# A change to a kernel

A Trainium2 kernel in Tile for eight cores. Each change is traced through the code before it is run; then its result is given, and at the end why.

## The inputs

From the reference program:

~~~python
D_MODEL = 1024
BATCH = 1
SEQ = 256
DEPTH = 2
PLE_DIM = 256
D_FF = 2752
M_HEADS = 4
M_HEAD_DIM = 256
M_WIDTH = M_HEADS * M_HEAD_DIM
M_CHUNK = 64
CONV_K = 4
A_Q_HEADS = 16
A_KV_HEADS = 4
A_HEAD_DIM = 64
A_GROUP = A_Q_HEADS // A_KV_HEADS
A_WIDTH = A_Q_HEADS * A_HEAD_DIM
A_KV_WIDTH = A_KV_HEADS * A_HEAD_DIM
WINDOW = 128
A_BLOCK = 128
EPS = 1e-6
N_IN = 4 * M_WIDTH + 2 * M_HEADS + A_WIDTH + 2 * A_KV_WIDTH + 2 * D_MODEL
kernel_name = "hybrid_mlstm_swa_macaron_ple"
_drawn_inputs = setup_float32
def setup_float32(seed: int = 0) -> dict:
    key = jax.random.key(0)
    ks = jax.random.split(key, 32)
    def w(k, fan_in, fan_out, scale=1.0):
        return jax.random.normal(k, (DEPTH, fan_in, fan_out), jnp.float32) * (scale * fan_in ** -0.5)
    def gain(k, n):
        return 1.0 + 0.05 * jax.random.normal(k, (DEPTH, n), jnp.float32)
    f_bias = jnp.linspace(3.0, 6.0, M_HEADS, dtype=jnp.float32)[None, :] + 0.1 * jax.random.normal(ks[10], (DEPTH, M_HEADS), jnp.float32)
    return {
        "x": jax.random.normal(ks[0], (BATCH, SEQ, D_MODEL), jnp.float32),
        "p": jax.random.normal(ks[1], (DEPTH, BATCH, SEQ, PLE_DIM), jnp.float32),
        "ffn1_norm": gain(ks[2], D_MODEL),
        "ffn1_w_gate": w(ks[3], D_MODEL, D_FF),
        "ffn1_w_up": w(ks[4], D_MODEL, D_FF),
        "ffn1_w_down": w(ks[5], D_FF, D_MODEL, 0.5),
        "mix_norm": gain(ks[6], D_MODEL),
        "w_in": w(ks[7], D_MODEL, N_IN),
        "m_conv_w": jax.random.normal(ks[8], (DEPTH, CONV_K, 2 * M_WIDTH), jnp.float32) * (CONV_K ** -0.5),
        "m_conv_b": 0.02 * jax.random.normal(ks[9], (DEPTH, 2 * M_WIDTH), jnp.float32),
        "m_igate_b": 0.1 * jax.random.normal(ks[11], (DEPTH, M_HEADS), jnp.float32),
        "m_fgate_b": f_bias,
        "m_out_norm": gain(ks[12], M_WIDTH),
        "a_q_norm": gain(ks[13], A_HEAD_DIM),
        "a_k_norm": gain(ks[14], A_HEAD_DIM),
        "a_sinks": 0.5 * jax.random.normal(ks[15], (DEPTH, A_Q_HEADS), jnp.float32),
        "w_branch_m": w(ks[16], M_WIDTH, D_MODEL),
        "w_branch_a": w(ks[17], A_WIDTH, D_MODEL),
        "w_out": w(ks[18], D_MODEL, D_MODEL, 0.5),
        "ffn2_norm": gain(ks[19], D_MODEL),
        "ffn2_w_gate": w(ks[20], D_MODEL, D_FF),
        "ffn2_w_up": w(ks[21], D_MODEL, D_FF),
        "ffn2_w_down": w(ks[22], D_FF, D_MODEL, 0.5),
        "ple_norm": gain(ks[23], D_MODEL),
        "ple_gate_w": w(ks[24], D_MODEL, D_MODEL),
        "ple_proj_w": w(ks[25], PLE_DIM, D_MODEL, 0.5),
    }
def setup_float32(seed=0):
    import zlib
    import numpy as np
    out = dict(_drawn_inputs(seed))
    spreads = {}
    factors = {'ffn1_norm': 3.786,
     'mix_norm': 3.174,
     'm_conv_b': 46.192,
     'm_igate_b': 200.0,
     'm_out_norm': 5.676,
     'a_q_norm': 8.0,
     'a_k_norm': 8.0,
     'a_sinks': 56.852,
     'ffn2_norm': 4.157,
     'ple_norm': 37.663}
    for name, (base, spread) in spreads.items():
        noise = np.random.default_rng([zlib.crc32(name.encode()), seed]).standard_normal(out[name].shape)
        drawn = base * np.exp(spread * noise) if base else spread * noise
        out[name] = __import__('jax').numpy.asarray(drawn.astype(out[name].dtype))
    for name, factor in factors.items():
        out[name] = (out[name] * factor).astype(out[name].dtype)
    return out
def setup_inputs():
    return {k: jnp.asarray(v).astype(jnp.bfloat16) for k, v in setup_float32(0).items()}
~~~

## The kernel

This version passes the check below. Parts that the changes do not touch are left out, as marked.

~~~python
import math
import concourse.bass as bass
from concourse import mybir
BF = mybir.dt.bfloat16
HF = mybir.dt.float16
F32 = mybir.dt.float32
AF = mybir.ActivationFunctionType
ALU = mybir.AluOpType
AX = mybir.AxisListType
GROUP = [list(range(8))]
ALL = ("core_a", "core_b", "hbm")
PAIR = ("core_a", "core_b")
P = 128
T = 256
KC = 8
EPS = 1e-6
HALF = (slice(0, 128), slice(128, 256))
def input_shard_spec():
    return {
        "ffn1_w_gate": (None, None, ALL),
        "ffn1_w_up": (None, None, ALL),
        "ffn1_w_down": (None, ALL, None),
# ... lines 23 to 38 left out
def kernel(tc, ins, outs):
    nc = tc.nc
    pid = nc.sync.partition_id()
    head = nc.sync.snap(pid // 2)
    with (
        tc.sbuf_pool(name="const", bufs=1) as cp,
        tc.sbuf_pool(name="wts", bufs=1) as wp,
        tc.sbuf_pool(name="exch", bufs=1) as xp,
        tc.sbuf_pool(name="work", bufs=2) as kp,
        tc.psum_pool(name="ps", bufs=1) as pp,
    ):
        Kernel(tc, nc, ins, outs, pid, head, cp, wp, xp, kp, pp).run()
class Kernel:
    def __init__(self, tc, nc, ins, outs, pid, head, cp, wp, xp, kp, pp):
        self.tc, self.nc, self.ins, self.outs = tc, nc, ins, outs
        self.pid, self.head = pid, head
        self.cp, self.wp, self.xp, self.kp, self.pp = cp, wp, xp, kp, pp
    def const(self, name, shape, dt):
        return self.cp.tile(shape, dt, name=name, tag=name)
    def work(self, name, shape, dt, bufs=2):
        if name in ("it", "ft", "ab", "lf", "nm"):
            return self.kp.tile(shape, dt, name=name, tag="rowf", bufs=3)
        if name in ("am", "d2", "hm", "ma", "mm", "tp", "pls", "t1", "gz"):
            return self.kp.tile(shape, dt, name=name, tag="f32", bufs=4)
        if name in ("hb", "ho"):
            return self.kp.tile(shape, dt, name=name, tag={"hb": "hg", "ho": "sq"}[name], bufs=2)
        if name in ("aqk", "ar", "tg", "asq", "qn", "act", "hmb", "ha", "mg", "e2"):
            bufs = 1
        return self.kp.tile(shape, dt, name=name, tag=name, bufs=bufs)
    def psA(self, name, dt=F32, shape=None):
        return self.pp.tile(shape or [P, 512], dt, name=name, tag="A", bufs=4)
    def psB(self, name, dt=F32, shape=None):
        return self.pp.tile(shape or [P, 512], dt, name=name, tag="B", bufs=3)
    def psS(self, name, dt=F32, shape=None):
        return self.pp.tile(shape or [P, 512], dt, name=name, tag="S", bufs=1)
    def run(self):
        nc, tc = self.nc, self.tc
        self.h = self.const("hres", [P, T], F32)
        self.last = None
        self.load_x()
        self.plan()
        self.need("f1", 0)
        self.need("mixif", 0)
        self.need("mixaqk", 0)
        self.small_params()
        self.consts()
        self.pend = []
        self.sem_i = self.hi = self.ai = 0
        self.shared = {}
        with tc.collective(replica_groups=GROUP, shared_outs=self.exchange_tiles(), sems=54) as cc:
            self.cc = cc
            eng = mybir.EngineType
            guard = tc.manual_schedule(engines={eng.PE, eng.Activation, eng.DVE, eng.Pool})
            guard.__enter__()
            self.first_input()
            self.masks()
            for L in range(2):
                self.ffn(L, "f1", 2 + L)
                self.mix(L, 4 + L)
                self.ffn(L, "f2", 6 + L)
                self.ple(L, 1 if L == 0 else None)
            guard.__exit__(None, None, None)
    def table(self, name):
        self.nc.scalar.preload_act_table_set({"silu": "silu_and_others", "ln": "natural_log_exp_and_others"}[name])
    def mm(self, *a, **k):
        self.last = self.nc.tensor.matmul(*a, **k)
        return self.last
    def warm(self, n):
        if n <= 0:
            return
        pw = self.psS("wm")
        for _ in range(n):
            self.nc.tensor.matmul(pw[:], self.wz[:, 0:P], self.wz[:], start=True, stop=True)
    def emit(self, gate):
        key, cost, fn = self.queue.pop(0)
        d = fn()
        if gate is not None:
            self.tc.add_manual_dep(d.ins, gate.ins.name, mybir.DependencyInfo(mybir.DependencyClass.Sync, mybir.DependencyReason.DATA), reason="weight load pacing")
        return cost
    def pump(self, us):
        self.credit = min(self.credit + us, 2.0)
        while self.queue and self.credit > 0.5 * self.queue[0][1]:
            self.credit -= self.emit(self.last)
    def need(self, nm, L):
        while any(q[0] == (nm, L) for q in self.queue):
            self.emit(self.last)
        return self.W[{"mix": "mix", "pps": "ple"}.get(nm[:3], nm), L]
    def plan(self):
        nc, ins = self.nc, self.ins
        pid, head = self.pid, self.head
        self.W, self.queue, self.credit = {}, [], 0.0
        W = self.W
        def lazy(key, name, shape, bufs=2):
            def get():
                d = W.setdefault(key, {})
                if name not in d:
                    d[name] = self.wtile(name, shape, bufs)
                return d[name]
            return get
        def add(key, cost, out, src):
            self.queue.append((key, cost, lambda: nc.sync.dma_start(out=out(), in_=src())))
        def ffn(L, nm, key):
            key = (key, L)
            wg, wu, wd = lazy(key, "wg", [P, KC, 344]), lazy(key, "wu", [P, KC, 344]), lazy(key, "wd", [P, 3, 1024])
            for t, n in ((wg, "_w_gate"), (wu, "_w_up")):
                for k in (0, 4):
                    add(key, 1.0, lambda t=t, k=k: t()[:, k : k + 4, :], lambda n=n, k=k: ins[nm + n][L].rearrange("(k p) f -> p k f", p=P)[:, k : k + 4, :])
            d = ins[nm + "_w_down"]
            for m in range(2):
                add(key, 0.75, lambda m=m: wd()[:, m, :], lambda m=m: d[L, m * P : (m + 1) * P, :])
            add(key, 0.5, lambda: wd()[0:88, 2, :], lambda: d[L, 256:344, :])
# ... lines 150 to 152 left out
            def sub(n):
                return ("mix" + n, L)
            def sl(s, t, c0, off, n, cost, ks=(0, 8)):
                add(sub(s), cost, lambda: t()[:, ks[0] : ks[1], c0 : c0 + n], lambda: win[L, :, bass.ds(off, n)].rearrange("(k p) f -> p k f", p=P)[:, ks[0] : ks[1], :])
# ... lines 157 to 177 left out
        def ple(L):
            key = ("ple", L)
            wg, wp, pn = lazy(key, "wpg", [P, KC, P]), lazy(key, "wpp", [P, 2, P]), lazy(key, "pn", [P, 2, T])
            kp = ("pps", L)
            add(kp, 0.4, lambda: pn()[:], lambda: ins["p"][L, 0].rearrange("(a p) f -> p a f", p=P))
            add(kp, 0.4, lambda: wp()[:], lambda: ins["ple_proj_w"][L].rearrange("(k p) f -> p k f", p=P))
            return lambda: add(key, 1.4, lambda: wg()[:], lambda: ins["ple_gate_w"][L].rearrange("(k p) f -> p k f", p=P))
        for L in range(2):
# ... lines 186 to 190 left out
    def share(self, L, name, shape, dt, init=None, bufs=1):
        key = (L, name)
        if key not in self.shared:
            t = self.work(name, shape, dt, bufs=bufs)
            if init is not None:
                init(t)
            self.shared[key] = t
        return self.shared[key]
    def consts(self):
# ... lines 200 to 203 left out
        self.ident = self.const("ident", [P, P], BF)
        nc.gpsimd.memset(self.ident[:], 1.0)
        nc.gpsimd.affine_select(self.ident[:], self.ident[:], pattern=[[-1, P]], compare_op=ALU.is_equal, fill=0.0, base=0, channel_multiplier=1)
        nc.vector.tensor_copy(self.identf[:], self.ident[:])
        self.identh = self.const("identh", [P, P], HF)
        nc.vector.tensor_copy(self.identh[:], self.ident[:])
        self.ones = self.const("ones", [P, P], BF)
        nc.vector.memset(self.ones[:], 1.0)
        self.inv_d = self.const("inv_d", [8, 1], BF)
        nc.vector.memset(self.inv_d[:], 1.0 / 1024)
# ... lines 214 to 228 left out
        nc.vector.memset(self.lneps[:], math.log(EPS))
        self.onerow = self.const("onerow", [1, T], F32)
        nc.vector.memset(self.onerow[:], 1.0)
        self.mone = self.const("mone", [1, P], F32)
        nc.vector.memset(self.mone[:], -1.0)
        self.onerowb = self.const("onerowb", [1, P], BF)
        nc.vector.memset(self.onerowb[:], 1.0)
    def masks(self):
        nc = self.nc
        self.maskT = self.const("maskT", [P, 1, P], F32)
        nc.gpsimd.memset(self.maskT[:], 0.0)
        nc.gpsimd.affine_select(self.maskT[:], self.maskT[:], pattern=[[0, 1], [1, P]], compare_op=ALU.is_ge, fill=-1e30, base=0, channel_multiplier=-1)
        self.maskA = self.const("maskA", [P, 2, 2, P], F32)
        nc.gpsimd.memset(self.maskA[:], 0.0)
        nc.gpsimd.affine_select(self.maskA[:, :, 0, :], self.maskA[:, :, 0, :], pattern=[[0, 2], [1, P]], compare_op=ALU.is_gt, fill=-1e30, base=0, channel_multiplier=-1)
        nc.gpsimd.affine_select(self.maskA[:, :, 1, :], self.maskA[:, :, 1, :], pattern=[[0, 2], [-1, P]], compare_op=ALU.is_ge, fill=-1e30, base=0, channel_multiplier=1)
    def exchange_tiles(self):
        xp = self.xp
        n = 3
        self.hT = [xp.tile([P, KC, T], HF, name=f"hT{i}", tag=f"hT{i}") for i in range(n)]
        self.st = [xp.tile([8, T], BF, name=f"st{i}", tag=f"st{i}") for i in range(n)]
        self.a2a = [xp.tile([P, KC, T], HF, name=f"a2a{i}", tag=f"a2a{i}") for i in range(2)]
        self.hmG = xp.tile([P, KC, T], HF, name="hmG", tag="hmG")
        self.haG = xp.tile([P, KC, T], HF, name="haG", tag="haG")
        self.mgG = xp.tile([P, KC, T], HF, name="mgG", tag="mgG")
        self.outG = xp.tile([P, 2, KC, P], BF, name="outG", tag="outG")
        return [t[:] for t in [*self.hT, *self.st, *self.a2a, self.hmG, self.haG, self.mgG, self.outG]]
    def sem(self):
        s = self.cc.sems[self.sem_i]
        self.sem_i += 1
        return s
    def gather(self, dst, src, pat="R p f -> S p R f", **kw):
        s = self.sem()
        kw = kw or {"repeat": pat}
        inc = self.cc.remote_dma_broadcast_einops(dst, src, remote_sem=s, **kw)
        self.cc.wait_inc(s, inc, acquire=[dst])
    def load_x(self):
        nc = self.nc
        x = self.ins["x"]
        self.xa = self.kp.tile([P, 2, 1024], BF, name="xa", tag="dn", bufs=1)
        for a in range(2):
            nc.sync.dma_start(out=self.xa[:, a, :], in_=x[0, a * P : (a + 1) * P, :])
        self.xo = self.const("xo", [P, 2, P], BF)
        self.prow = self.const("prow", [10, P], BF)
        self.frow = self.const("frow", [8, P], BF)
        ins = self.ins
        nc.scalar.dma_start(out=self.frow[:], in_=ins["ffn1_norm"][0].rearrange("(k p) -> k p", p=P))
        self.crow = self.const("crow", [10, 512], BF)
    def small_params(self):
        nc, ins = self.nc, self.ins
        nc.sync.dma_start(out=self.prow[0:2, :], in_=ins["ffn1_norm"][:, bass.ds(self.pid * P, P)])
        nc.sync.dma_start(out=self.xo[:], in_=ins["x"][0, :, bass.ds(self.pid * P, P)].rearrange("(a p) f -> p a f", p=P))
        for o in range(2):
            nc.sync.dma_start(out=self.crow[0:8, o * 256 : (o + 1) * 256], in_=ins["m_conv_w"][:, :, bass.ds(self.head * 256 + o * 1024, 256)].rearrange("l j c -> (l j) c"))
            nc.sync.dma_start(out=self.crow[8:10, o * 256 : (o + 1) * 256], in_=ins["m_conv_b"][:, bass.ds(self.head * 256 + o * 1024, 256)])
    def first_input(self):
# ... lines 285 to 292 left out
        junk = self.kp.tile([P, 1024], BF, name="junk", tag="sc", bufs=2)
# ... lines 294 to 305 left out
    def param_loads(self):
        nc, ins = self.nc, self.ins
        for i, n in enumerate(("mix_norm", "ffn2_norm", "ple_norm", "m_out_norm")):
            nc.scalar.dma_start(out=self.prow[2 + 2 * i : 4 + 2 * i, :], in_=ins[n][:, :])
        self.arow = self.const("arow", [4, P], BF)
        for i, n in enumerate(("a_q_norm", "a_k_norm")):
            nc.scalar.dma_start(out=self.arow[2 * i : 2 * i + 2, 0:64], in_=ins[n][:, :])
        self.sinkb = self.const("sink_b", [P, 4], BF)
        nc.scalar.dma_start(out=self.sinkb[:], in_=ins["a_sinks"][:, :].flatten()[None, :].to_broadcast([P, 4]))
        self.gbb = self.const("gb_b", [1, 4], BF)
        nc.scalar.dma_start(out=self.gbb[:, 0:2], in_=ins["m_igate_b"][:, :].rearrange("l o -> o l"))
        nc.scalar.dma_start(out=self.gbb[:, 2:4], in_=ins["m_fgate_b"][:, :].rearrange("l o -> o l"))
    def conv_params(self):
# ... lines 319 to 321 left out
        pw = self.psS("pgp", BF, [P, 16])
        nc.tensor.transpose(pw[:, 0:10], self.prow[:], self.ident[0:10, 0:10])
        nc.tensor.transpose(pw[:, 10:14], self.arow[:], self.ident[0:4, 0:4])
        nc.vector.tensor_copy(self.gp[:], pw[:, 0:10])
        self.ga = self.const("ga", [P, 4], F32)
        nc.vector.tensor_copy(self.ga[:], pw[:, 10:14])
        self.gph = self.const("gph", [P, 8], F32)
        nc.vector.tensor_scalar(self.gph[:], self.gp[:, 0:8], 0.5, None, ALU.mult)
        self.g_mo = self.const("g_mo", [P, 2], F32)
        nc.vector.tensor_scalar(self.g_mo[:], self.gp[:, 8:10], 0.5, None, ALU.mult)
        self.g_aqm = self.const("g_aqm", [P, 2, 2], F32)
        nc.vector.memset(self.g_aqm[:], 0.0)
        for e in range(2):
            es = slice(e * 64, (e + 1) * 64)
            nc.vector.tensor_copy(self.g_aqm[es, :, e], self.ga[es, 0:2])
        self.g_ak = self.ga[:, 2:4]
        self.sink = self.const("sink", [P, 4], F32)
        nc.vector.tensor_copy(self.sink[:], self.sinkb[:])
        self.gb = self.const("gb", [1, 4], F32)
        nc.vector.tensor_copy(self.gb[:], self.gbb[:])
        self.cwp = self.const("cwp", [P, 4, 10], F32)
        pc = self.psS("pcw", BF, [P, 4, 16])
        for i in range(4):
            nc.tensor.transpose(pc[:, i, 0:10], self.crow[:, i * P : (i + 1) * P], self.ident[0:10, 0:10])
        nc.vector.tensor_copy(self.cwp[:], pc[:, :, 0:10])
        pt = self.psS("pt", BF, [P, T])
        for a in range(2):
            nc.tensor.transpose(pt[:, a * P : (a + 1) * P], self.xo[:, a, :], self.ident[:])
        nc.vector.tensor_copy(self.h[:], pt[:])
    def conv_diag(self, L):
        nc = self.nc
        dg = self.wp.tile([P, 4, 4, P], BF, name="dg", tag="dg", bufs=1)
        for i in range(4):
            for j in range(4):
                nc.vector.tensor_scalar(dg[:, i, j, :], self.ident[:], self.cwp[:, i, 4 * L + j : 4 * L + j + 1], None, ALU.mult)
        return dg
    def wtile(self, name, shape, bufs):
        return self.wp.tile(shape, BF, name=name, tag=name, bufs=bufs)
    def pre_h(self, gi):
        if gi is None:
            return None
        hgp = self.work("hgp", [P, T], F32, bufs=1)
        self.nc.vector.tensor_scalar(hgp[:], self.h[:], self.gp[:, gi : gi + 1], None, ALU.mult)
        return hgp
    def send_h(self, x, src, hgp, gi):
        nc = self.nc
        ts = HALF[x]
        i = self.hi % 3
        hg = self.work("hg", [P, P], HF)
        nc.vector.scalar_tensor_tensor(hg[:], src, self.gph[:, gi : gi + 1], hgp[:, ts], ALU.mult, ALU.add)
        self.gather(self.hT[i][:, :, ts], hg[:])
        nc.vector.scalar_tensor_tensor(self.h[:, ts], src, 0.5, self.h[:, ts], ALU.mult, ALU.add)
        sq = self.work("sq", [P, P], BF)
        nc.scalar.activation(sq[:], self.h[:, ts], AF.Square)
        self.hi += x
        return sq
    def send_st(self, x, sq):
        nc = self.nc
        ts = HALF[x]
        i = (self.hi - x) % 3
        ps = self.psS("pst", F32, [1, P])
        nc.tensor.matmul(ps[:], self.ones[:, 0:1], sq[:], start=True, stop=True)
        row = self.work("row", [1, P], BF)
        nc.scalar.activation(row[:], ps[:], AF.Copy)
        self.gather(self.st[i][:, ts], row[:], pat="R p f -> S (R p) f")
    def defer(self, x, sq):
        self.pend.append((x, sq))
    def flush(self):
        for x, sq in self.pend:
            self.send_st(x, sq)
        self.pend = []
    def recv(self):
        i = (self.hi - 1) % 3
        return self.hT[i], self.st[i]
    def rstd_col(self, x, st):
        nc = self.nc
        rcol = self.work("rcol", [P, 1], F32, bufs=4)
        vc = self.work("vc", [P, 1], F32)
        if st is None:
            nc.vector.tensor_scalar(vc[:], self.xms[:, x : x + 1], EPS, None, ALU.add)
        else:
            ps = self.psS("pcol", F32, [P, 1])
            self.mm(ps[:], st[:, HALF[x]], self.inv_d[:], start=True, stop=True)
            nc.vector.tensor_scalar(vc[:], ps[:], EPS, None, ALU.add)
        nc.gpsimd.tensor_tensor(rcol[:], vc[:], self.nhalf[:, 0:1], ALU.pow)
        return rcol
    def rstd_row(self, x, rcol, R):
        pr = self.psS("pr", F32, [P, P])
        self.mm(pr[:], rcol[:].to_broadcast([P, P]), self.identf[:], start=True, stop=True)
        self.nc.scalar.activation(R[:, HALF[x]], pr[:], AF.Copy)
    def ffn(self, L, nm, gnext):
        nc = self.nc
        w = self.need(nm, L)
        wg, wu, wd = w["wg"], w["wu"], w["wd"]
        if (nm, L) == ("f1", 0):
            hT, st = self.xT, None
        else:
            hT, st = self.recv()
        a2a = self.a2a[self.ai % 2]
        self.ai += 1
        act = self.work("act", [P, 3, T], HF)
        R = self.work("R", [P, T], F32, 1)
        def pgu(x, m, pg, slot, mid=None):
            mw = 128 if m < 2 else 88
            for u, wt in enumerate((wg, wu)):
                for k in range(KC):
                    self.mm(pg[0:mw, slot, u, :], wt[:, k, m * P : m * P + mw], hT[:, k, HALF[x]], start=(k == 0), stop=(k == 7))
                    if k == 0 and u == 0 and (x == 0 or (nm, L) != ("f1", 0)):
                        self.pump(1.35)
                self.flush()
        def evict(x, m0, n, mw, pg):
            ts = HALF[x]
            rb = R[0:mw, ts][:, None, :].to_broadcast([mw, n, P])
            t1 = self.work("t1", [P, 2, P], F32)
            nc.vector.tensor_tensor(t1[0:mw, 0:n, :], pg[0:mw, 0:n, 0, :], rb, ALU.mult)
            sg = self.work("sg", [P, 2, P], HF)
            nc.scalar.activation(sg[0:mw, 0:n, :], t1[0:mw, 0:n, :], AF.Silu)
            t2 = self.work("t2", [P, 2, P], HF)
            nc.vector.tensor_tensor(t2[0:mw, 0:n, :], pg[0:mw, 0:n, 1, :], rb, ALU.mult)
            nc.vector.tensor_tensor(act[0:mw, m0 : m0 + n, ts], sg[0:mw, 0:n, :], t2[0:mw, 0:n, :], ALU.mult)
        for x in range(2):
            pg = self.psB("pgu", F32, [P, 2, 2, P])
            pgu(x, 0, pg, 0)
            rcol = self.rstd_col(x, st)
            pgu(x, 1, pg, 1)
            self.rstd_row(x, rcol, R)
            evict(x, 0, 2, P, pg)
            pg = self.psB("pgu", F32, [P, 2, 2, P])
            pgu(x, 2, pg, 0)
            evict(x, 2, 1, 88, pg)
        dn = self.work("dn", [P, 2, KC, P], HF, 1)
        for x in range(2):
            ts = HALF[x]
            pd = [self.psA(f"pd{i}", F32, [P, 4, P]) for i in range(2)]
            for m in range(3):
                mw = 128 if m < 2 else 88
                for c in range(KC):
                    self.mm(pd[c // 4][:, c % 4, :], wd[0:mw, m, c * P : (c + 1) * P], act[0:mw, m, ts], start=(m == 0 and c % 4 == 0), stop=(m == 2), skip_group_check=True)
            nc.vector.tensor_copy(dn[:, x, 0:4, :], pd[0][:])
            nc.scalar.activation(dn[:, x, 4:8, :], pd[1][:], AF.Copy)
            self.gather(a2a[:, :, ts], dn[:, x], rearrange="R p S f -> S p R f")
        if (nm, L) == ("f1", 0):
            self.conv_params()
        hgp = self.pre_h(gnext)
        if nm == "f1":
            self.table("ln")
            self.prep_mix(L)
        self.warm(2)
        self.hop("po", lambda x, k: (self.ident[:], a2a[:, k, HALF[x]]), hgp, gnext)
    def hop(self, name, operands, hgp, gnext):
        sq = None
        for x in range(2):
            po = self.psB(name, F32, [P, P])
            for k in range(KC):
                lhs, rhs = operands(x, k)
                self.mm(po[:], lhs, rhs, start=(k == 0), stop=(k == 7))
            sq = self.send_h(x, po[:], hgp, gnext)
            if x == 0:
                self.warm(3)
                self.send_st(0, sq)
        self.defer(1, sq)
    def prep_mix(self, L):
        nc = self.nc
        self.need("mixif", L)
        w = self.need("mixaqk", L)
        w["if"] = self.wtile("wif", [P, KC, 33], 2)
        head = nc.gpsimd.snap(nc.gpsimd.partition_id() // 2)
        nc.gpsimd.memset(w["if"][:], 0.0)
        for i in range(2):
            nc.gpsimd.tensor_copy(w["if"][:, :, 32 * i : 32 * i + 1], w["wifr"][:, :, bass.ds(head + 4 * i, 1)])
        nc.gpsimd.tensor_copy(w["waqk"][:, :, 192:256], w["waqk"][:, :, 128:192])
    def mix(self, L, gnext):
        nc = self.nc
        hT, st = self.recv()
        w = self.need("mixaqk", L)
        Ls = slice(L, L + 1)
        W = lambda n, s, d, b=2: self.work(n, s, d, bufs=b)
# ... lines 499 to 502 left out
        kn = W("kn", [P, T], HF, 1)
        rB = W("rB", [1, T], F32, 1)
        rC = W("rC", [1, T], F32, 1)
        rG = W("rG", [1, T], F32, 1)
        cc = W("ccol", [P, 2], F32, 1)
        dg = self.conv_diag(L)
        hgp = self.pre_h(gnext)
        paq = self.psB("paq", F32, [P, 2, T])
        for x in range(2):
            for i in range(2):
                for k in range(KC):
                    self.mm(paq[:, i, HALF[x]], w["waqk"][:, k, i * P : (i + 1) * P], hT[:, k, HALF[x]], start=(k == 0), stop=(k == 7))
                    if k == 0:
                        self.pump(0.8)
                self.flush()
        asq = W("asq", [P, 2, T], BF)
        nc.scalar.activation(asq[:], paq[:], AF.Square)
        pR = self.psS("pR", F32, [P, T])
        self.mm(pR[:], self.inv8[:], st[:], start=True, stop=True)
        R = W("R", [P, T], F32, 1)
        nc.scalar.activation(R[:], pR[:], AF.Ln, bias=self.epsc[:])
        nc.scalar.activation(R[:], R[:], AF.Exp, scale=-0.5)
        pif = self.psB("pif", F32, [33, T])
        for k in range(KC):
            self.mm(pif[:], w["if"][:, k, :], hT[:, k, :], start=(k == 0), stop=(k == 7))
            if k == 0:
                self.pump(1.0)
        ift = W("ift", [33, T], F32, 1)
        nc.vector.tensor_tensor(ift[:], pif[:], R[0:33], ALU.mult)
        ft = W("ft", [1, T], F32)
        nc.vector.tensor_scalar(ft[:], ift[32:33, :], self.gb[:, 2 + L : 3 + L], None, ALU.add)
        pss = self.psA("pss", F32, [P, 2, T])
        for i in range(2):
            self.mm(pss[:, i, :], self.eps8[:], st[:], start=(i == 0), stop=False, skip_group_check=True)
        for i in range(2):
            self.mm(pss[:, i, :], self.blk[:], asq[:, i, :], start=False, stop=True, skip_group_check=True)
        pcol = self.psS("pcol", F32, [P, 2])
        for a in range(2):
            self.mm(pcol[:, a : a + 1], st[:, HALF[a]], self.inv_d[:], start=True, stop=True)
        ar = W("ar", [P, 2, T], F32)
        nc.scalar.activation(ar[:], pss[:], AF.Ln, bias=self.eps2[:])
        nc.scalar.activation(ar[:], ar[:], AF.Exp, scale=-0.5)
        ab = W("ab", [1, T], F32)
        nc.scalar.activation(ab[:], ft[:], AF.Abs)
        nc.scalar.activation(ab[:], ab[:], AF.Exp, scale=-1.0)
        nc.scalar.activation(ab[:], ab[:], AF.Ln, bias=1.0)
        rcol = W("rcol2", [P, 2], F32)
        nc.scalar.activation(rcol[:], pcol[:], AF.Ln, bias=self.epsc[:])
        nc.scalar.activation(rcol[:], rcol[:], AF.Exp, scale=-0.5)
        qn = W("qn", [P, 2, T], HF)
        nc.vector.scalar_tensor_tensor(kn[:], paq[:, 1, :], self.g_ak[:, Ls], ar[:, 1, :], ALU.mult, ALU.mult)
        for e in range(2):
            nc.vector.scalar_tensor_tensor(qn[:, e, :], paq[:, 0, :], self.g_aqm[:, L, e : e + 1], ar[:, 0, :], ALU.mult, ALU.mult)
        lf = W("lf", [1, T], F32)
        nc.vector.scalar_tensor_tensor(lf[:], ft[:], 0.0, ab[:], ALU.min, ALU.subtract)
        nc.vector.tensor_tensor_scan(rB[:], self.onerow[:], lf[:], 0.0, ALU.mult, ALU.add)
        self.need("mixv", L)
        for a in range(2):
            pv = self.psB("pv", F32, [P, 320])
            for k in range(KC):
                self.mm(pv[:], hT[:, k, HALF[a]], w["wv"][:, k, :], start=(k == 0), stop=(k == 7))
                if k == 0:
                    self.pump(2.0)
            nc.scalar.activation(v[:, a, :], pv[:], AF.Copy, scale=rcol[:, a : a + 1])
        pscs = []
        for a in range(2):
            psc = self.psA("psc", F32, [P, 2, (a + 1) * P])
            pscs.append(psc)
            for e in range(2):
                self.mm(psc[:, e, :], qn[:, e, HALF[a]], kn[:, 0 : (a + 1) * P], start=True, stop=True)
        scs = {}
        def soft(a):
            nk = a + 1
            sc = W("sc", [P, 2, nk * P], F32)
            mk = self.maskA[:, :, 2 - nk : 2, :].rearrange("p e n k -> p e (n k)")
            nc.vector.scalar_tensor_tensor(sc[:], pscs[a][:], 0.125, mk, ALU.mult, ALU.add)
            mx = W("mx", [P, 2], F32)
            nc.vector.tensor_reduce(mx[:], sc[:], AX.X, ALU.max)
            snk = self.sink[:, 2 * L : 2 * L + 2]
            nc.vector.tensor_tensor(mx[:], mx[:], snk, ALU.max)
            nmx = W("nmx", [P, 2], F32)
            nc.vector.tensor_scalar(nmx[:], mx[:], -1.0, None, ALU.mult)
            es_ = W("es_", [P, 2], F32)
            nc.vector.tensor_tensor(es_[:], snk, mx[:], ALU.subtract)
            pe = W("pe", [P, 2, nk * P], F32)
            rs = W("rs", [P, 2], F32)
            for e in range(2):
                nc.scalar.activation(pe[:, e, :], sc[:, e, :], AF.Exp, bias=nmx[:, e : e + 1], accum_out=rs[:, e : e + 1])
            nc.scalar.activation(es_[:], es_[:], AF.Exp)
            scs[a] = (nk, pe, rs, es_)
        pTs = {}
        def probs(a):
            nk, pe, rs, es_ = scs[a]
            nc.vector.tensor_tensor(rs[:], rs[:], es_[:], ALU.add)
            nc.vector.reciprocal(rs[:], rs[:])
            pb = W("pb", [P, 2, nk * P], HF)
            for e in range(2):
                nc.vector.tensor_scalar(pb[:, e, :], pe[:, e, :], rs[:, e : e + 1], None, ALU.mult)
            ptp = self.psS("ptp", HF, [P, 2, 2, P])
            for e in range(2):
                for n in range(nk):
                    nc.tensor.transpose(ptp[:, e, n, :], pb[:, e, n * P : (n + 1) * P], self.identh[:])
            pT = W("pT", [P, 2, 2, P], HF)
            nc.vector.tensor_copy(pT[:, :, 0:nk, :], ptp[:, :, 0:nk, :])
            pTs[a] = (nk, pT)
        pzs = {}
        def qmm(i):
            pz = pzs[i] = self.psB("pz", F32, [P, T])
            for k in range(KC):
                self.mm(pz[:], w["wqk"][:, k, i * P : (i + 1) * P], hT[:, k, :], start=(k == 0), stop=(k == 7))
                if k == 0:
                    self.pump(1.5)
        def zev(i):
            nc.vector.tensor_tensor(z[:, i, 3 : 3 + T], pzs[i][:], R[:], ALU.mult)
        gz = W("gz3", [P, 3, T], HF, 1)
        tg = W("tg", [P, 3, T], HF)
        def gmm(i):
            pg = self.psB("pg3", F32, [P, T])
            for k in range(KC):
                self.mm(pg[:], w["wgt"][:, k, i * P : (i + 1) * P], hT[:, k, :], start=(k == 0), stop=(k == 7))
                if k == 0 and i == 0:
                    self.pump(1.0)
            nc.vector.tensor_tensor(gz[:, i, :], pg[:], R[:], ALU.mult)
        self.need("mixqk", L)
        qmm(0)
        soft(0)
        nc.vector.scalar_tensor_tensor(rC[:], ift[0:1, :], self.gb[:, Ls], rB[:], ALU.add, ALU.subtract)
        nc.vector.tensor_tensor_scan(rG[:], self.onerow[:], rC[:], 0.0, ALU.mult, ALU.max)
        qmm(1)
        pG = self.psA("pG")
        self.mm(pG[:, 0:T], self.mone[:], rG[:], start=True, stop=True)
        pc = self.psS("pc", F32, [P, 2])
        for a in range(2):
            self.mm(pc[:, a : a + 1], rC[:, HALF[a]], self.onerow[:, 0:1], start=True, stop=True)
        soft(1)
        zev(0)
        nc.vector.tensor_copy(cc[:], pc[:])
        am = W("am3", [P, 3, P], F32, 1)
        nc.vector.tensor_tensor(am[:, 0, :], pG[:, 0:P], self.maskT[:, 0, :], ALU.add)
        nc.vector.tensor_tensor(am[:, 2, :], pG[:, P:T], self.maskT[:, 0, :], ALU.add)
        zev(1)
        nm = W("nm", [1, T], F32)
        nc.gpsimd.tensor_tensor(nm[:], rB[:], rG[:], ALU.add)
        nc.vector.tensor_scalar(nm[:], nm[:], -28.0, None, ALU.max)
        nc.scalar.activation(am[:, 0, :], am[:, 0, :], AF.Exp, bias=cc[:, 0:1])
        nc.scalar.activation(am[:, 1, :], pG[:, P:T], AF.Exp, bias=cc[:, 0:1])
        nc.scalar.activation(am[:, 2, :], am[:, 2, :], AF.Exp, bias=cc[:, 1:2])
        e2 = W("e2", [1, T], BF)
        nc.scalar.activation(e2[:], nm[:], AF.Exp, scale=-2.0, bias=self.lneps[:])
        self.table("silu")
        qmm(2)
        qmm(3)
        probs(0)
        zev(2)
        zev(3)
        self.need("mixg", L)
        for i in range(4):
            pcv = self.psB("pcv", F32, [P, T])
            for j in range(4):
                self.mm(pcv[:], dg[:, i, j, :], z[:, i, j : j + T], start=(j == 0), stop=(j == 3))
            nc.scalar.activation(qk[:, i, :], pcv[:], AF.Silu, bias=self.cb(L, i))
        probs(1)
        Pms, hms, sqns, d2s = [], [], [], []
        for x in range(2):
            pS = self.psB("pS", F32, [P, 2, P])
            for j in range(x + 1):
                for d in range(2):
                    self.mm(pS[:, j, :], qk[:, 2 + d, HALF[j]], qk[:, d, HALF[x]], start=(d == 0), stop=(d == 1))
            Pm = W("Pm", [P, 2, P], HF)
            nc.vector.scalar_tensor_tensor(Pm[:, 0 : x + 1, :], pS[:, 0 : x + 1, :], 0.0625, am[:, x : 2 * x + 1, :], ALU.mult, ALU.mult)
            Pms.append(Pm)
        pha = self.psS("pha", F32, [P, T])
        for a in range(2):
            nk, pT = pTs[a]
            for e in range(2):
                for n in range(nk):
                    self.mm(pha[e * 64 : (e + 1) * 64, HALF[a]], v[:, n, 256:320], pT[:, e, n, :], start=(n == 0), stop=(n == nk - 1))
        ha = W("ha", [P, T], HF)
        nc.vector.tensor_copy(ha[:], pha[:])
        self.gather(self.haG[:], ha[:])
        self.mm(pG[:, T : 2 * T], self.onerowb[:], e2[:], start=True, stop=True)
        gmm(0)
        nc.scalar.activation(tg[:, 0, :], gz[:, 0, :], AF.Tanh, scale=0.5)
        self.table("ln")
        nc.vector.tensor_scalar(tg[:, 0, :], tg[:, 0, :], 1.0, None, ALU.add)
        for x in range(2):
            Pm = Pms[x]
            pn = self.psA("pn", F32, [P, 3, P])
            for i in range(3):
                for j in range(x + 1):
                    lhs = v[:, j, i * P : (i + 1) * P] if i < 2 else self.ones[:]
                    self.mm(pn[:, i, :], lhs, Pm[:, j, :], start=(j == 0), stop=(j == x))
            sqn = W("sqn", [P, 2, P], BF)
            nc.scalar.activation(sqn[:], pn[:, 0:2, :], AF.Square, scale=1.0 / 16)
            d2 = W("d2", [P, P], F32)
            nc.scalar.activation(d2[:], pn[:, 2, :], AF.Square, scale=1e-3)
            hm1 = W("hm1", [P, P], F32)
            nc.vector.scalar_tensor_tensor(hm1[:], pn[:, 0, :], self.g_mo[:, Ls], tg[:, 0, HALF[x]], ALU.mult, ALU.mult)
            hms.append(hm1)
            sqns.append(sqn)
            d2s.append(d2)
        hmb = W("hmb", [P, 2, P], HF)
        for x in range(2):
            pq = self.psB("pq", F32, [P, P])
            for i in range(2):
                self.mm(pq[:], self.ones[:], sqns[x][:, i, :], start=(i == 0), stop=(i == 1))
            d2 = d2s[x]
            nc.vector.tensor_tensor(d2[:], d2[:], pG[:, T + x * P : T + (x + 1) * P], ALU.max)
            nc.vector.scalar_tensor_tensor(d2[:], d2[:], 1e-19, pq[:], ALU.max, ALU.add)
            nc.scalar.activation(d2[:], d2[:], AF.Ln)
            nc.scalar.activation(d2[:], d2[:], AF.Exp, scale=-0.5)
        for x in range(2):
            self.hm_out(x, hmb, hms[x], d2s[x])
        self.table("silu")
        gmm(2)
        gmm(1)
        nc.scalar.activation(tg[:, 1:3, :], gz[:, 1:3, :], AF.Tanh, scale=0.5)
        self.need("mixb", L)
        pa = self.psB("pa", F32, [P, T])
        for k in range(KC):
            self.mm(pa[:], w["wb"][:, 1, k, :], self.haG[:, k, :], start=(k == 0), stop=(k == 7))
        ma = W("ma", [P, T], F32)
        nc.vector.scalar_tensor_tensor(ma[:], tg[:, 2, :], 1.0, pa[:], ALU.add, ALU.mult)
        mg = W("mg", [P, 2, P], HF)
        for x in range(2):
            ts = HALF[x]
            pm = self.psB("pm", F32, [P, P])
            for k in range(KC):
                self.mm(pm[:], w["wb"][:, 0, k, :], self.hmG[:, k, ts], start=(k == 0), stop=(k == 7))
            mm = W("mm", [P, P], F32)
            nc.vector.scalar_tensor_tensor(mm[:], tg[:, 1, ts], 1.0, pm[:], ALU.add, ALU.mult)
            nc.vector.tensor_tensor(mg[:, x, :], mm[:], ma[:, ts], ALU.add)
            self.gather(self.mgG[:, :, ts], mg[:, x, :])
        self.ple_proj(L)
        self.warm(2)
        self.hop("po2", lambda x, k: (w["wb"][:, 2, k, :], self.mgG[:, k, HALF[x]]), hgp, gnext)
    def hm_out(self, x, hmb, hm1, d2):
        self.nc.vector.tensor_tensor(hmb[:, x, :], hm1[:], d2[:], ALU.mult)
        self.gather(self.hmG[:, :, HALF[x]], hmb[:, x, :])
    def cb(self, L, i):
        return self.cwp[:, i, 8 + L : 9 + L]
    def ple_proj(self, L):
        nc = self.nc
        w = self.need("pps", L)
        wp, pn = w["wpp"], w["pn"]
        pT = self.kp.tile([P, 2, T], BF, name="plT", tag="asq", bufs=1)
        for f in range(2):
            ptp = self.psS("pltp", BF, [P, T])
            for a in range(2):
                nc.tensor.transpose(ptp[:, a * P : (a + 1) * P], pn[:, a, f * P : (f + 1) * P], self.ident[:])
            nc.vector.tensor_copy(pT[:, f, :], ptp[:])
        pl = self.psB("pl", F32, [P, T])
        for f in range(2):
            self.mm(pl[:], wp[:, f, :], pT[:, f, :], start=(f == 0), stop=(f == 1))
        pls = self.pls = self.kp.tile([P, T], HF, name="plsb", tag="plsb", bufs=1)
        nc.vector.tensor_copy(pls[:], pl[:])
    def ple(self, L, gnext):
        nc = self.nc
        w = self.need("ple", L)
        wg, pls = w["wpg"], self.pls
        hT, st = self.recv()
        hgp = self.pre_h(gnext)
        R = self.work("R", [P, T], F32, 1)
        pg = self.psB("plg", F32, [P, T])
        rcols = []
        for x in range(2):
            for k in range(KC):
                self.mm(pg[:, HALF[x]], wg[:, k, :], hT[:, k, HALF[x]], start=(k == 0), stop=(k == 7))
            self.flush()
            rcols.append(self.rstd_col(x, st))
        for x in range(2):
            ts = HALF[x]
            self.rstd_row(x, rcols[x], R)
            gzp = self.work("gzp", [P, P], F32)
            nc.vector.tensor_tensor(gzp[:], pg[:, ts], R[:, ts], ALU.mult)
            tp = self.work("tp", [P, P], F32)
            nc.scalar.activation(tp[:], gzp[:], AF.Tanh, scale=0.5)
            nc.vector.scalar_tensor_tensor(tp[:], tp[:], 1.0, pls[:, ts], ALU.add, ALU.mult)
            if gnext is not None:
                sq = self.send_h(x, tp[:], hgp, gnext)
                if x == 0:
                    self.send_st(0, sq)
                else:
                    self.defer(1, sq)
            else:
                self.finish(x, tp)
    def finish(self, x, tp):
        nc = self.nc
        hb = self.work("hb", [P, P], BF)
        nc.vector.scalar_tensor_tensor(hb[:], tp[:], 0.5, self.h[:, HALF[x]], ALU.mult, ALU.add)
        pt = self.psS("ptf", BF, [P, P])
        nc.tensor.transpose(pt[:], hb[:], self.ident[:])
        ho = self.work("ho", [P, P], BF)
        nc.scalar.activation(ho[:], pt[:], AF.Copy)
        self.gather(self.outG[:, x, :, :], ho[:])
        nc.sync.dma_start(out=self.outs[0][0, HALF[x], :], in_=self.outG[:, x, :, :].rearrange("p r f -> p (r f)"))
~~~

## The check

Each version is built for the chip and then run in the instruction-level simulator with its race detector on. The run must end, and the outputs must be finite and agree with the reference within bounds. A version can fail by a data race, a semaphore race, a deadlock, NaN or inf, wrong values, a read of memory that it has not written, or a refusal by the build. The simulator fills memory that was never written with NaN and refuses most reads of bytes that still belong to an earlier tile. Tile gives a tile its slot at its first write; tiles of one tag take their slots in the order in which the code first writes them, while other ready work may be reordered; a deadlock over slots is found when the kernel is built.

## Change 1, to the kernel above

~~~diff
--- before.py
+++ after.py
@@ -235,13 +235,13 @@
         nc.vector.memset(self.onerowb[:], 1.0)
     def masks(self):
         nc = self.nc
-        self.maskT = self.const("maskT", [P, 1, P], F32)
+        self.maskT = self.const("maskT", [P, P], BF)
         nc.gpsimd.memset(self.maskT[:], 0.0)
-        nc.gpsimd.affine_select(self.maskT[:], self.maskT[:], pattern=[[0, 1], [1, P]], compare_op=ALU.is_ge, fill=-1e30, base=0, channel_multiplier=-1)
-        self.maskA = self.const("maskA", [P, 2, 2, P], F32)
+        nc.gpsimd.affine_select(self.maskT[:], self.maskT[:], pattern=[[1, P]], compare_op=ALU.is_ge, fill=-1e30, base=0, channel_multiplier=-1)
+        self.maskA = self.const("maskA", [P, 2, P], BF)
         nc.gpsimd.memset(self.maskA[:], 0.0)
-        nc.gpsimd.affine_select(self.maskA[:, :, 0, :], self.maskA[:, :, 0, :], pattern=[[0, 2], [1, P]], compare_op=ALU.is_gt, fill=-1e30, base=0, channel_multiplier=-1)
-        nc.gpsimd.affine_select(self.maskA[:, :, 1, :], self.maskA[:, :, 1, :], pattern=[[0, 2], [-1, P]], compare_op=ALU.is_ge, fill=-1e30, base=0, channel_multiplier=1)
+        nc.gpsimd.affine_select(self.maskA[:, 0, :], self.maskA[:, 0, :], pattern=[[1, P]], compare_op=ALU.is_gt, fill=-1e30, base=0, channel_multiplier=-1)
+        nc.gpsimd.affine_select(self.maskA[:, 1, :], self.maskA[:, 1, :], pattern=[[-1, P]], compare_op=ALU.is_ge, fill=-1e30, base=0, channel_multiplier=1)
     def exchange_tiles(self):
         xp = self.xp
         n = 3
@@ -337,6 +337,8 @@
         self.g_ak = self.ga[:, 2:4]
         self.sink = self.const("sink", [P, 4], F32)
         nc.vector.tensor_copy(self.sink[:], self.sinkb[:])
+        self.sink8 = self.const("sink8", [P, 4], F32)
+        nc.vector.tensor_scalar(self.sink8[:], self.sink[:], 8.0, None, ALU.mult)
         self.gb = self.const("gb", [1, 4], F32)
         nc.vector.tensor_copy(self.gb[:], self.gbb[:])
         self.cwp = self.const("cwp", [P, 4, 10], F32)
@@ -374,11 +376,11 @@
         sq = self.work("sq", [P, P], BF)
         nc.scalar.activation(sq[:], self.h[:, ts], AF.Square)
         self.hi += x
-        return sq
+        return sq, i
     def send_st(self, x, sq):
         nc = self.nc
         ts = HALF[x]
-        i = (self.hi - x) % 3
+        sq, i = sq
         ps = self.psS("pst", F32, [1, P])
         nc.tensor.matmul(ps[:], self.ones[:, 0:1], sq[:], start=True, stop=True)
         row = self.work("row", [1, P], BF)
@@ -427,8 +429,7 @@
                 for k in range(KC):
                     self.mm(pg[0:mw, slot, u, :], wt[:, k, m * P : m * P + mw], hT[:, k, HALF[x]], start=(k == 0), stop=(k == 7))
                     if k == 0 and u == 0 and (x == 0 or (nm, L) != ("f1", 0)):
-                        self.pump(1.35)
-                self.flush()
+                        self.pump(0.0 if x + m == 0 else 1.6)
         def evict(x, m0, n, mw, pg):
             ts = HALF[x]
             rb = R[0:mw, ts][:, None, :].to_broadcast([mw, n, P])
@@ -443,6 +444,7 @@
             pg = self.psB("pgu", F32, [P, 2, 2, P])
             pgu(x, 0, pg, 0)
             rcol = self.rstd_col(x, st)
+            self.flush()
             pgu(x, 1, pg, 1)
             self.rstd_row(x, rcol, R)
             evict(x, 0, 2, P, pg)
@@ -543,7 +545,7 @@
         nc.scalar.activation(ar[:], pss[:], AF.Ln, bias=self.eps2[:])
         nc.scalar.activation(ar[:], ar[:], AF.Exp, scale=-0.5)
         ab = W("ab", [1, T], F32)
-        nc.scalar.activation(ab[:], ft[:], AF.Abs)
+        nc.vector.scalar_tensor_tensor(ab[:], ft[:], -1.0, ft[:], ALU.mult, ALU.max)
         nc.scalar.activation(ab[:], ab[:], AF.Exp, scale=-1.0)
         nc.scalar.activation(ab[:], ab[:], AF.Ln, bias=1.0)
         rcol = W("rcol2", [P, 2], F32)
@@ -568,26 +570,28 @@
         for a in range(2):
             psc = self.psA("psc", F32, [P, 2, (a + 1) * P])
             pscs.append(psc)
+            mk = self.maskA[:, 1 - a : 2, :]
             for e in range(2):
-                self.mm(psc[:, e, :], qn[:, e, HALF[a]], kn[:, 0 : (a + 1) * P], start=True, stop=True)
+                self.mm(psc[:, e, :], self.ident[:], mk, start=(e == 0), stop=False, skip_group_check=True)
+        for a in range(2):
+            for e in range(2):
+                self.mm(pscs[a][:, e, :], qn[:, e, HALF[a]], kn[:, 0 : (a + 1) * P], start=False, stop=True, skip_group_check=True)
         scs = {}
         def soft(a):
             nk = a + 1
-            sc = W("sc", [P, 2, nk * P], F32)
-            mk = self.maskA[:, :, 2 - nk : 2, :].rearrange("p e n k -> p e (n k)")
-            nc.vector.scalar_tensor_tensor(sc[:], pscs[a][:], 0.125, mk, ALU.mult, ALU.add)
+            psc = pscs[a]
             mx = W("mx", [P, 2], F32)
-            nc.vector.tensor_reduce(mx[:], sc[:], AX.X, ALU.max)
-            snk = self.sink[:, 2 * L : 2 * L + 2]
-            nc.vector.tensor_tensor(mx[:], mx[:], snk, ALU.max)
+            nc.vector.tensor_reduce(mx[:], psc[:], AX.X, ALU.max)
+            cols = slice(2 * L, 2 * L + 2)
+            nc.vector.tensor_tensor(mx[:], mx[:], self.sink8[:, cols], ALU.max)
             nmx = W("nmx", [P, 2], F32)
-            nc.vector.tensor_scalar(nmx[:], mx[:], -1.0, None, ALU.mult)
+            nc.vector.tensor_scalar(nmx[:], mx[:], -0.125, None, ALU.mult)
             es_ = W("es_", [P, 2], F32)
-            nc.vector.tensor_tensor(es_[:], snk, mx[:], ALU.subtract)
+            nc.vector.tensor_tensor(es_[:], self.sink[:, cols], nmx[:], ALU.add)
             pe = W("pe", [P, 2, nk * P], F32)
             rs = W("rs", [P, 2], F32)
             for e in range(2):
-                nc.scalar.activation(pe[:, e, :], sc[:, e, :], AF.Exp, bias=nmx[:, e : e + 1], accum_out=rs[:, e : e + 1])
+                nc.scalar.activation(pe[:, e, :], psc[:, e, :], AF.Exp, bias=nmx[:, e : e + 1], scale=0.125, accum_out=rs[:, e : e + 1])
             nc.scalar.activation(es_[:], es_[:], AF.Exp)
             scs[a] = (nk, pe, rs, es_)
         pTs = {}
@@ -626,27 +630,27 @@
         self.need("mixqk", L)
         qmm(0)
         soft(0)
+        soft(1)
         nc.vector.scalar_tensor_tensor(rC[:], ift[0:1, :], self.gb[:, Ls], rB[:], ALU.add, ALU.subtract)
         nc.vector.tensor_tensor_scan(rG[:], self.onerow[:], rC[:], 0.0, ALU.mult, ALU.max)
         qmm(1)
-        pG = self.psA("pG")
-        self.mm(pG[:, 0:T], self.mone[:], rG[:], start=True, stop=True)
+        pG = self.psA("pG", F32, [P, 3, P])
+        for i, a in enumerate((0, 1, 1)):
+            self.mm(pG[:, i, :], self.mone[:], rG[:, HALF[a]], start=(i == 0), stop=(i == 1), skip_group_check=True)
+        for i in (0, 2):
+            self.mm(pG[:, i, :], self.ident[:], self.maskT[:], start=False, stop=True, skip_group_check=True)
         pc = self.psS("pc", F32, [P, 2])
         for a in range(2):
             self.mm(pc[:, a : a + 1], rC[:, HALF[a]], self.onerow[:, 0:1], start=True, stop=True)
-        soft(1)
+        nc.vector.tensor_copy(cc[:], pc[:])
         zev(0)
-        nc.vector.tensor_copy(cc[:], pc[:])
         am = W("am3", [P, 3, P], F32, 1)
-        nc.vector.tensor_tensor(am[:, 0, :], pG[:, 0:P], self.maskT[:, 0, :], ALU.add)
-        nc.vector.tensor_tensor(am[:, 2, :], pG[:, P:T], self.maskT[:, 0, :], ALU.add)
         zev(1)
         nm = W("nm", [1, T], F32)
         nc.gpsimd.tensor_tensor(nm[:], rB[:], rG[:], ALU.add)
         nc.vector.tensor_scalar(nm[:], nm[:], -28.0, None, ALU.max)
-        nc.scalar.activation(am[:, 0, :], am[:, 0, :], AF.Exp, bias=cc[:, 0:1])
-        nc.scalar.activation(am[:, 1, :], pG[:, P:T], AF.Exp, bias=cc[:, 0:1])
-        nc.scalar.activation(am[:, 2, :], am[:, 2, :], AF.Exp, bias=cc[:, 1:2])
+        for i, a in enumerate((0, 0, 1)):
+            nc.scalar.activation(am[:, i, :], pG[:, i, :], AF.Exp, bias=cc[:, a : a + 1])
         e2 = W("e2", [1, T], BF)
         nc.scalar.activation(e2[:], nm[:], AF.Exp, scale=-2.0, bias=self.lneps[:])
         self.table("silu")
@@ -660,6 +664,7 @@
             pcv = self.psB("pcv", F32, [P, T])
             for j in range(4):
                 self.mm(pcv[:], dg[:, i, j, :], z[:, i, j : j + T], start=(j == 0), stop=(j == 3))
+            self.pump(1.0)
             nc.scalar.activation(qk[:, i, :], pcv[:], AF.Silu, bias=self.cb(L, i))
         probs(1)
         Pms, hms, sqns, d2s = [], [], [], []
@@ -680,7 +685,6 @@
         ha = W("ha", [P, T], HF)
         nc.vector.tensor_copy(ha[:], pha[:])
         self.gather(self.haG[:], ha[:])
-        self.mm(pG[:, T : 2 * T], self.onerowb[:], e2[:], start=True, stop=True)
         gmm(0)
         nc.scalar.activation(tg[:, 0, :], gz[:, 0, :], AF.Tanh, scale=0.5)
         self.table("ln")
@@ -703,12 +707,13 @@
             d2s.append(d2)
         hmb = W("hmb", [P, 2, P], HF)
         for x in range(2):
-            pq = self.psB("pq", F32, [P, P])
+            pq = self.psB("pq", F32, [P, 2, P])
+            self.mm(pq[:, 1, :], self.onerowb[:], e2[:, HALF[x]], start=True, stop=True, skip_group_check=True)
             for i in range(2):
-                self.mm(pq[:], self.ones[:], sqns[x][:, i, :], start=(i == 0), stop=(i == 1))
+                self.mm(pq[:, 0, :], self.ones[:], sqns[x][:, i, :], start=False, stop=(i == 1), skip_group_check=True)
             d2 = d2s[x]
-            nc.vector.tensor_tensor(d2[:], d2[:], pG[:, T + x * P : T + (x + 1) * P], ALU.max)
-            nc.vector.scalar_tensor_tensor(d2[:], d2[:], 1e-19, pq[:], ALU.max, ALU.add)
+            nc.vector.tensor_tensor(d2[:], d2[:], pq[:, 1, :], ALU.max)
+            nc.vector.scalar_tensor_tensor(d2[:], d2[:], 1e-19, pq[:, 0, :], ALU.max, ALU.add)
             nc.scalar.activation(d2[:], d2[:], AF.Ln)
             nc.scalar.activation(d2[:], d2[:], AF.Exp, scale=-0.5)
         for x in range(2):
@@ -768,8 +773,9 @@
         for x in range(2):
             for k in range(KC):
                 self.mm(pg[:, HALF[x]], wg[:, k, :], hT[:, k, HALF[x]], start=(k == 0), stop=(k == 7))
+            rcols.append(self.rstd_col(x, st))
             self.flush()
-            rcols.append(self.rstd_col(x, st))
+        tps = []
         for x in range(2):
             ts = HALF[x]
             self.rstd_row(x, rcols[x], R)
@@ -777,15 +783,17 @@
             nc.vector.tensor_tensor(gzp[:], pg[:, ts], R[:, ts], ALU.mult)
             tp = self.work("tp", [P, P], F32)
             nc.scalar.activation(tp[:], gzp[:], AF.Tanh, scale=0.5)
-            nc.vector.scalar_tensor_tensor(tp[:], tp[:], 1.0, pls[:, ts], ALU.add, ALU.mult)
+            tps.append(tp)
+        for x in range(2):
+            tp = tps[x]
+            nc.vector.scalar_tensor_tensor(tp[:], tp[:], 1.0, pls[:, HALF[x]], ALU.add, ALU.mult)
             if gnext is not None:
-                sq = self.send_h(x, tp[:], hgp, gnext)
-                if x == 0:
-                    self.send_st(0, sq)
-                else:
-                    self.defer(1, sq)
+                tps[x] = self.send_h(x, tp[:], hgp, gnext)
             else:
                 self.finish(x, tp)
+        if gnext is not None:
+            self.send_st(0, tps[0])
+            self.defer(1, tps[1])
     def finish(self, x, tp):
         nc = self.nc
         hb = self.work("hb", [P, P], BF)
~~~

### Trace

1. Inventory, in diff order.
- `masks`: `maskT` becomes [128,128] bf16 and `maskA` becomes [128,2,128] bf16. The selects lose their zero-step dimension.
- `conv_params`: a new const `sink8`, [128,4] fp32.
- `send_h` returns `(sq, i)`, and `send_st` unpacks it.
- `ffn`: the pump amounts change and `flush` moves behind `rstd_col`.
- `mix`, `ab`: `AF.Abs` becomes a DVE max.
- `psc`: masks are added by PE and `sc` is removed. `soft` reads PSUM.
- `soft(1)` moves up. `pG` becomes [128,3,128] with masks by PE.
- A `pump(1.0)` is added per `pcv`.
- The `e2` broadcast moves from `pG` to `pq[:, 1, :]`.
- `ple`: `rstd_col` precedes `flush`, and the sends are split from the gating loop.

2. Masks. Does the causal block keep its sense? `maskA[:, 1, :]` keeps p - k >= 0, so k <= q. `maskA[:, 0, :]` keeps k - p > 0, the window edge. `maskA[:, 1 - a : 2, :]` gives [block 1] for a=0 and [block 0, block 1] for a=1, against key columns 0:128 and 0:256. This equals the old `2 - nk : 2`. -1e30 is finite in bf16. Both tiles are fully memset before the selects, and `masks()` runs before the layer loop.

3. Mask matmuls. `self.mm(psc[:, e, :], self.ident[:], mk, start=(e == 0), stop=False, ...)`: lhsT is the symmetric identity, so out[m, n] = mask[m, n]; the other products are zeros. Both operands are bf16 in SBUF, and N is 128 or 256. `mk` is [128,nk,128] against a two-dimensional output of the same element count and the same walking order. The Trainium skill does not say whether a builder compares ranks, so this stays a small open point.

4. Written bits in `psc`. For a=1 the tile is 2*256*4 = 2048 bytes, exactly one bank. e=0 with start clears the whole bank's bits and writes columns 0:256. e=1 without start finds clear bits and overwrites 256:512. The `qn` matmuls without start then find set bits and add. The Trainium skill's PSUM page states this clear-then-overwrite rule, and that TensorE matmuls land in program order. For a=0 the same holds in a 1 KiB part of another bank. Each region ends with `stop=True`.

5. Scaling in `soft`. `mx` is the maximum of the raw score and 8*sink; `nmx = -mx/8`. The exponent is psc*0.125 + nmx, the old value. `es_ = sink + nmx` equals sink - max. A masked score gives exp(-1.25e29), which is 0. `accum_out` still fills `rs`. Each DVE instruction has at most one PSUM input. Who writes `sink8` first? `conv_params` runs inside `ffn(0, "f1")`, before any `mix`, and `sink` is copied on the line above.

6. Tag A, four slots. The order in `mix` is `pss`, `psc0`, `psc1`, `pG`, `pn`, `pn`. The first `pn` needs the slot of `pss`, whose last read is the Ln into `ar`. The second needs `psc0`, whose last reads are soft(0)'s exponentials. Both are issued long before. `pG` formerly lived past the `pn` tiles; its last read is now an exponential before `qmm(2)`. No wait points backwards.

7. `soft(1)` moved up. DVE then reduces `psc1` before `rC`. `psc1` was finished by PE before `qmm(0)`, so DVE waits on nothing later. `pe`, `rs`, `mx`, `nmx` and `es_` have two buffers for two calls. Tag B runs `pv0, pv1, pz0, pz1, pz2, pz3`. `pz1` needs `pv0`'s ACT copy, `pz2` needs `pv1`'s copy and `pz3` needs `zev(0)`, which stands before `qmm(2)`. No cycle appears.

8. `pG`. Loop `(0, 1, 1)`: slot 0 holds -rG half 0, slots 1 and 2 hold half 1. Only i=0 starts, so slots 1 and 2 overwrite on clear bits. The masks are added to 0 and 2 only. Old `am[:, 1, :]` was the unmasked half 1 with `cc[:, 0:1]`. The new biases `(0, 0, 1)` match all three. Does `cc` exist in time? `tensor_copy(cc[:], pc[:])` stands before the exponentials. fp32 and bf16 matmuls share the bank, but each writes fp32 PSUM.

9. `pq`. With x=0, `pq[:, 1, :]` starts and clears the bank; `pq[:, 0, :]` with i=0 and start False overwrites clear bits, and i=1 adds. Stale bits of an earlier tag-B tile are thus removed. Could DVE read `pq[:, 1, :]` while PE writes `pq[:, 0, :]`? All three matmuls are traced first, and Tile orders same-bank accesses of two engines within a tensor, so the max waits. `e2` is a [1,256] bf16 tile with one buffer, rewritten only in the next layer after these reads.

10. `ab`: max(-ft, ft) is |ft|. The `rowf` tag order ft, ab, lf, nm is unchanged; `nm` takes the slot of `ft`, last read by `lf`. The DVE operands start at partition 0.

11. `send_h` and `send_st`. Does every caller pass the pair? `hop` passes `sq` from `send_h` to `send_st(0, sq)` and `defer(1, sq)`; `flush` forwards it. Index: with hi=4, x=0 gives i=1 and x=1 gives i=1 before hi becomes 5. In `ple` both `send_h` calls now precede `send_st(0)`. The old formula would have given 5 % 3 = 2, but the carried i stays 1. `sq` has two buffers for two live tiles.

12. Flush placement. Is `st` read before it is gathered? In `ffn` x=0, `rstd_col` reads `st[:, HALF[0]]`, gathered by `send_st(0)` earlier. `flush` then gathers HALF[1], before `rstd_col(1)`. In `ple` the order is the same. `mix` still flushes within the `paq` loop, ahead of `pR`. Tag S has one slot: `pcol` is released by the `vc` read on DVE, then `pst`, released by the ACT `row` copy, then `pr`. Each release precedes the next first write in trace order. The semaphore count and its per-core order stay uniform across cores.

13. `ple` split. Two `tp` tiles live in tag `f32` with four buffers. `gzp` has two buffers, and `hg` has two for two sends. `finish` uses `tps[x]` before replacement, in the `gnext is None` branch. Both `plg` halves are consumed before sends, so no rotating `hT` is overwritten earlier than before.

14. Pumps. An `ffn` gave 6*1.35 = 8.1 and now gives 5*1.6 = 8.0. The first gave 4.05 and now gives 3.2. `mix` gains 4.0. `pump(0.0)` leaves the credit as it was. Could the extra loading run into a two-buffer weight slot too early? The third `wg` needs f1 of layer 0, already finished in `mix(0)`. The queue stays in order of use, and `need` forces whatever is late. The mixer costs in `plan` are left out, so a full sum cannot be formed; the printed lines show no cycle.

15. Weighing. The riskiest new accesses are the shared-bank groups in `psc`, `pG` and `pq`. Each is closed by its single `start` as the first matmul of the bank. What remains is the rank of `mk` and the unseen costs, neither shown to fail. The forecast is that this version passes.

Verdict before the run: it passes the check (chance of passing: 85 in 100).

### Result

The version passed the check.

## Why change 1 passed

A near version failed with a data race:

~~~text
concourse.bass_interp.WorkerRaceCondition: Worker process crashed during simulation: 1 (exit code 1), 2 (exit code 1), 3 (exit code 1), 4 (exit code 1), 5 (exit code 1), 6 (exit code 1), 7 (exit code 1), 8 (exit code 1)
Worker 1 raised bass_rust.RaceCondition: Multi-core race on st1_180: prior op issued by core 1, current op issued by core 1 (detected on core 0)
WRITE(st1_180) without proper synchronization with prior op WRITE(st1_180) that updates collective_23_88 to 16, but this WRITE only waited on collective_23_88 >= 0.
[cut]
~~~

From that version to this one:

~~~diff
--- before.py
+++ after.py
@@ -377,9 +377,9 @@
         nc.scalar.activation(sq[:], self.h[:, ts], AF.Square)
         self.hi += x
-        return sq
+        return sq, i
     def send_st(self, x, sq):
         nc = self.nc
         ts = HALF[x]
-        i = (self.hi - x) % 3
+        sq, i = sq
         ps = self.psS("pst", F32, [1, P])
         nc.tensor.matmul(ps[:], self.ones[:, 0:1], sq[:], start=True, stop=True)
~~~

The place most likely to break was `ple`, where both `send_h` calls now run before `self.send_st(0, tps[0])`. `send_h` ends with `self.hi += x`, so `hi` has already moved on. `return sq, i` and `sq, i = sq` carry the slot chosen by the matching `send_h`.

In the near version `send_st` recomputed `(self.hi - x) % 3`. Layer 0's `ple` starts with `hi` = 3, so both `hT` sends use slot 0. Afterwards `hi` = 4, and `send_st(0)` targets 4 % 3 = 1, half 0 of `st1`. The next `ffn` reads slot (4 - 1) % 3 = 0, so nothing reads that `st1` write. The hop at its end, with `hi` = 4, writes the same half of `st1` again.

`wait_inc` holds this core's later accesses to the acquired buffer. With no read of `st1` between, no send ahead of the second write to it follows from that count. The message fits: a WRITE of `st1_180` against a prior WRITE, with only `>= 0` waited on.

Counting the printed gathers from 0, and assuming the left-out lines hold none, the misdirected send is number 23, matching `collective_23_88`. So that pair is likely. The `hi` arithmetic comes from the code, the missing order from the message.

On a chip. No chip run of this version is shown, and a pass in the simulator leaves that open.

The trace in hindsight. Step 11 decided it: the carried `i` replaces a recomputed one. Its numbers are false for `ple`: "with hi=4" and "5 % 3 = 2, but the carried i stays 1". `ple` calls `send_h` only in layer 0, where `hi` is 3, the carried `i` is 0 and the old formula gives 4 % 3 = 1, as `st1` in the message shows.

Step 14 is false in "`pump(0.0)` leaves the credit as it was": its `while` loop may still emit and spend credit once `need` has changed the queue head. Its "The queue stays in order of use" rests on left-out `plan` lines.

The pass settles, for the build and simulator, step 3's doubt over the rank of `mk` and step 14's doubt over weight slots.

To carry over. When sends are regrouped around a shared rotating counter, work out by hand, for each send, the slot index that the code gives with the counter's value at that moment, and check that the receiver reads the slot that was written.
